# A change to a kernel

A Trainium2 kernel in Tile for eight cores. Each change is traced through the code before it is run; then its result is given, and at the end why.

## The inputs

From the reference program:

~~~python
D_MODEL = 1024
BATCH = 1
SEQ = 1024
DEPTH = 1
CHUNK = 64
EPS = 1e-6
GLA_HEADS = 4
GLA_DK = 128
GLA_DV = 128
GLA_LOWRANK = 16
GLA_TAU = 16.0
GLA_QK = GLA_HEADS * GLA_DK
GLA_V = GLA_HEADS * GLA_DV
SGU_GROUPS = 4
SGU_GROUP_DIM = 128
SGU_BLOCK = 128
SGU_W = SGU_GROUPS * SGU_GROUP_DIM
PEER_HEADS = 8
PEER_DKEY = 256
PEER_NKEYS = 128
PEER_TOPK = 16
PEER_EXPERTS = PEER_NKEYS * PEER_NKEYS
PEER_TOKEN_BLOCK = 128
IN_COLS = (GLA_QK, GLA_QK, GLA_V, GLA_V, GLA_LOWRANK, SGU_W, SGU_W, D_MODEL, D_MODEL)
IN_WIDTH = sum(IN_COLS)
kernel_name = "hybrid_gla_sgu_peer_block"
_drawn_inputs = setup_float32
def setup_float32(seed: int = 0) -> dict:
    key = jax.random.key(0)
    ks = jax.random.split(key, 24)
    f32 = jnp.float32
    L, D = DEPTH, D_MODEL
    nrm = lambda k, shape, scale: jax.random.normal(k, shape, f32) * scale
    return {
        "x": jax.random.normal(ks[0], (BATCH, SEQ, D), f32),
        "norm1_g": 1.0 + nrm(ks[1], (L, D), 0.02),
        "w_in": nrm(ks[2], (L, D, IN_WIDTH), D ** -0.5),
        "w_gate_up": nrm(ks[3], (L, GLA_LOWRANK, GLA_QK), GLA_LOWRANK ** -0.5),
        "b_gate": 1.0 + nrm(ks[4], (L, GLA_QK), 0.1),
        "gla_norm_g": 1.0 + nrm(ks[5], (L, GLA_V), 0.02),
        "sgu_ln_g": 1.0 + nrm(ks[6], (L, SGU_W), 0.02),
        "sgu_ln_b": nrm(ks[7], (L, SGU_W), 0.02),
        "sgu_w": nrm(ks[8], (L, SGU_GROUPS, SGU_BLOCK, SGU_BLOCK), 0.5 * SGU_BLOCK ** -0.5),
        "sgu_b": 1.0 + nrm(ks[9], (L, SGU_GROUPS, SGU_BLOCK), 0.02),
        "w_branch_a": nrm(ks[10], (L, GLA_V, D), GLA_V ** -0.5),
        "w_branch_b": nrm(ks[11], (L, SGU_W, D), SGU_W ** -0.5),
        "w_out": nrm(ks[12], (L, D, D), D ** -0.5),
        "norm2_g": 1.0 + nrm(ks[13], (L, D), 0.02),
        "peer_wq": nrm(ks[14], (L, D, PEER_HEADS * PEER_DKEY), D ** -0.5),
        "peer_k1": nrm(ks[15], (L, PEER_NKEYS, PEER_DKEY // 2), (PEER_DKEY // 2) ** -0.5),
        "peer_k2": nrm(ks[16], (L, PEER_NKEYS, PEER_DKEY // 2), (PEER_DKEY // 2) ** -0.5),
        "peer_u": nrm(ks[17], (L, PEER_EXPERTS, D), D ** -0.5),
        "peer_v": nrm(ks[18], (L, PEER_EXPERTS, D), PEER_HEADS ** -0.5),
        "final_g": 1.0 + nrm(ks[19], (D,), 0.02),
    }
def setup_float32(seed=0):
    import zlib
    import numpy as np
    out = dict(_drawn_inputs(seed))
    spreads = {}
    factors = {'gla_norm_g': 64.664,
     'sgu_ln_g': 140.776,
     'sgu_ln_b': 138.804,
     'sgu_b': 65.345,
     'final_g': 22.737,
     'norm2_g': 20.09}
    for name, (base, spread) in spreads.items():
        noise = np.random.default_rng([zlib.crc32(name.encode()), seed]).standard_normal(out[name].shape)
        drawn = base * np.exp(spread * noise) if base else spread * noise
        out[name] = __import__('jax').numpy.asarray(drawn.astype(out[name].dtype))
    for name, factor in factors.items():
        out[name] = (out[name] * factor).astype(out[name].dtype)
    return out
def setup_inputs():
    return {k: jnp.asarray(v).astype(jnp.bfloat16) for k, v in setup_float32(0).items()}
~~~

## The kernel

This version passes the check below.

~~~python
import numpy as np
import concourse.bass as bass
import concourse.tile as tile
from concourse import mybir
from concourse.kernels.custom_comms.mesh import (
    tile_mesh_allgather_device,
    tile_mesh_alltoall_device,
)
F32 = mybir.dt.float32
F16 = mybir.dt.float16
BF16 = mybir.dt.bfloat16
I32 = mybir.dt.int32
ACT = mybir.ActivationFunctionType
OP = mybir.AluOpType
AX = mybir.AxisListType
GROUPS = [list(range(8))]
EPS = 1e-6
TB = 16
def input_shard_spec():
    eight = ("core_a", "core_b", "hbm")
    return {
        "x": (None, eight, None),
        "peer_u": (None, eight, None),
        "peer_v": (None, eight, None),
    }
def kernel(tc, ins, outs):
    nc = tc.nc
    out = outs[0]
    V, S, G, T = nc.vector, nc.scalar, nc.gpsimd, nc.tensor
    c16 = np.zeros((128, 258), np.float16)
    c16[:, :128] = np.eye(128)
    s_i, t_i = np.meshgrid(np.arange(128), np.arange(128), indexing="ij")
    c16[:, 128:256] = (s_i > t_i) & (s_i // 64 == t_i // 64)
    c16[:64, 256] = 1
    c16[64:, 257] = 1
    c16_d = nc.inline_tensor(c16, name="const16")
    rk = np.zeros((8, 16), np.float32)
    for r in range(8):
        rk[r, :r] = 1
        rk[r, 8:] = 1 - rk[r, :8]
    rk_d = nc.inline_tensor(rk, name="rank_masks")
    with (
        tc.sbuf_pool(name="keep", bufs=1) as keep,
        tc.sbuf_pool(name="wts", bufs=5) as wts,
        tc.sbuf_pool(name="utp", bufs=2) as utp,
        tc.psum_pool(name="mm", bufs=6) as mm,
        tc.psum_pool(name="tp", bufs=2) as tp,
    ):
        def bank(shape=(128, 512), name="bank"):
            return mm.tile(list(shape), F32, name=name, tag="mm")
        def tbank(shape, dt, name="tb"):
            return tp.tile(list(shape), dt, name=name, tag="tp")
        def rsqrt_of(pool, ss, n, w, name):
            r = pool.tile([128, w], F32, name=name)
            G.tensor_scalar(r[:], ss, 1.0 / n, EPS, OP.mult, OP.add)
            G.tensor_tensor(r[:], r[:], mhalf[:, :w], OP.pow)
            return r
        x_sb = keep.tile([128, 1024], BF16, name="x_sb")
        nc.sync.dma_start(out=x_sb[:], in_=ins["x"][0, :, :])
        cst = keep.tile([128, 258], F16, name="cst")
        nc.sync.dma_start(out=cst[:], in_=c16_d[:, :])
        id16 = cst[:, 0:128]
        mask16 = cst[:, 128:256]
        cm16 = cst[:, 256:258]
        w_in = ins["w_in"][0, :, :].rearrange("(k p) c -> p k c", p=128)
        def load_w(src, name):
            t = wts.tile([128, 8, 512], BF16, name=name, tag="w")
            nc.sync.dma_start(out=t[:], in_=src)
            return t
        w_alr = keep.tile([128, 8, 16], BF16, name="w_alr")
        nc.sync.dma_start(out=w_alr[:], in_=w_in[:, :, 2048:2064])
        w_k = load_w(w_in[:, :, 512:1024], "w_k")
        w_v = load_w(w_in[:, :, 1024:1536], "w_v")
        w_q = load_w(w_in[:, :, 0:512], "w_q")
        vecs = keep.tile([24, 128], BF16, name="vecs")
        G.dma_start(out=vecs[0:8, :], in_=ins["norm1_g"][0, :].rearrange("(k p) -> k p", p=128))
        G.dma_start(out=vecs[8:16, :], in_=ins["norm2_g"][0, :].rearrange("(k p) -> k p", p=128))
        G.dma_start(out=vecs[16:20, :], in_=ins["gla_norm_g"][0, :].rearrange("(k p) -> k p", p=128))
        G.dma_start(out=vecs[20:24, :], in_=ins["sgu_ln_g"][0, :].rearrange("(k p) -> k p", p=128))
        wgu = keep.tile([17, 512], BF16, name="wgu")
        G.dma_start(out=wgu[0:16, :], in_=ins["w_gate_up"][0, :, :])
        G.dma_start(out=wgu[16:17, :], in_=ins["b_gate"][0:1, :])
        k12 = keep.tile([128, 2, 128], BF16, name="k12")
        G.dma_start(out=k12[:, 0, :], in_=ins["peer_k1"][0, :, :])
        G.dma_start(out=k12[:, 1, :], in_=ins["peer_k2"][0, :, :])
        ws_nat = keep.tile([128, 4, 128], BF16, name="ws_nat")
        G.dma_start(out=ws_nat[:], in_=ins["sgu_w"][0, :, :, :].rearrange("g i j -> i g j"))
        lb = keep.tile([2, 512], BF16, name="lb")
        G.memset(lb[:], 1.0)
        G.dma_start(out=lb[0:1, :], in_=ins["sgu_ln_b"][0:1, :])
        rb = keep.tile([2, 512], BF16, name="rb")
        G.dma_start(out=rb[1:2, :], in_=ins["sgu_b"][0:1, :, :].rearrange("o g i -> o (g i)"))
        gf = keep.tile([128, 1024], BF16, name="gf")
        G.dma_start(out=gf[:], in_=ins["final_g"][:].partition_broadcast(128))
        pid = nc.sync.partition_id()
        pm = keep.tile([128, 16], F32, name="pm")
        nc.sync.dma_start(out=pm[:], in_=rk_d[bass.ds(pid, 1), :].partition_broadcast(128))
        mhalf = keep.tile([128, 8], F32, name="mhalf")
        V.memset(mhalf[:], -0.5)
        idb = keep.tile([128, 128], BF16, name="idb")
        V.tensor_copy(idb[:], id16)
        ones16 = keep.tile([128, 1], BF16, name="ones16")
        V.memset(ones16[:], 1.0)
        h_sb = keep.tile([128, 1024], F32, name="h_sb")
        n2T = keep.tile([128, 8, 128], F16, name="n2T")
        kT = keep.tile([128, 2, 128], BF16, name="kT")
        vT = keep.tile([128, 24], F32, name="vT")
        ptv = tbank([128, 24], BF16)
        T.transpose(ptv[:], vecs[:], idb[0:24, 0:24])
        V.tensor_copy(vT[:], ptv[:])
        g1T, g2T, ggT, glT = vT[:, 0:8], vT[:, 8:16], vT[:, 16:20], vT[:, 20:24]
        with tc.sbuf_pool(name="s1", bufs=1) as s1:
            junk = s1.tile([128, 1024], F32, name="junk")
            ss1 = s1.tile([128, 1], F32, name="ss1")
            S.activation(junk[:], x_sb[:], ACT.Square, accum_out=ss1[:])
            r1 = rsqrt_of(s1, ss1[:], 1024.0, 1, "r1")
            n1 = s1.tile([128, 1024], F16, name="n1")
            V.tensor_scalar(n1[:], x_sb[:], r1[:], None, OP.mult)
            n1T = s1.tile([128, 8, 128], F16, name="n1T")
            ptn = tbank([128, 8, 128], F16)
            for k in range(8):
                T.transpose(ptn[:, k, :], n1[:, k * 128:(k + 1) * 128], id16)
            V.tensor_tensor(n1T[:], ptn[:], g1T.unsqueeze(2).to_broadcast([128, 8, 128]), OP.mult)
            def proj_row(w, name):
                p = bank(name=name)
                for k in range(8):
                    T.matmul(p[:], n1T[:, k, :], w[:, k, :], start=(k == 0), stop=(k == 7))
                return p
            def proj_col(w, name):
                p = bank((128, 4, 128), name=name)
                for j in range(4):
                    for k in range(8):
                        T.matmul(p[:, j, :], w[:, k, j * 128:(j + 1) * 128], n1T[:, k, :],
                                 start=(k == 0), stop=(k == 7))
                return p
            pal = bank((16, 128), name="pal")
            for k in range(8):
                T.matmul(pal[:], w_alr[:, k, :], n1T[:, k, :], start=(k == 0), stop=(k == 7))
            alT = s1.tile([17, 128], F16, name="alT")
            V.memset(alT[:], 1.0)
            V.tensor_copy(alT[0:16, :], pal[:])
            pz = bank(name="pz")
            T.matmul(pz[:], alT[:], wgu[:], start=True, stop=True)
            az = s1.tile([128, 512], F32, name="az")
            S.activation(az[:], pz[:], ACT.Abs)
            S.activation(az[:], az[:], ACT.Exp, scale=-1.0)
            S.activation(az[:], az[:], ACT.Ln, bias=1.0)
            la = s1.tile([128, 512], F16, name="la")
            V.scalar_tensor_tensor(la[:], pz[:], 0.0, az[:], OP.min, OP.subtract)
            pD = bank(name="pD")
            T.matmul(pD[:], mask16, la[:], start=True, stop=True)
            eD = s1.tile([128, 512], F32, name="eD")
            S.activation(eD[:], pD[:], ACT.Exp, scale=1.0 / 16.0)
            ptot = bank((128, 4, 2), name="ptot")
            for hh in range(4):
                T.matmul(ptot[:, hh, :], la[:, hh * 128:(hh + 1) * 128], cm16, start=True, stop=True)
            dec = s1.tile([128, 4, 2], F32, name="dec")
            S.activation(dec[:], ptot[:], ACT.Exp, scale=1.0 / 16.0)
            pk = proj_row(w_k, "pk")
            kd = s1.tile([128, 512], F16, name="kd")
            V.tensor_tensor(kd[:], pk[:], eD[:], OP.mult)
            pv = proj_row(w_v, "pv")
            v16 = s1.tile([128, 512], F16, name="v16")
            S.activation(v16[:], pv[:], ACT.Copy)
            kv = []
            for c in range(2):
                p = bank((128, 4, 128), name="pkv")
                for hh in range(4):
                    T.matmul(p[:, hh, :], kd[c * 64:(c + 1) * 64, hh * 128:(hh + 1) * 128],
                             v16[c * 64:(c + 1) * 64, hh * 128:(hh + 1) * 128], start=True, stop=True)
                t = s1.tile([128, 4, 128], F32, name=f"kv{c}")
                if c == 0:
                    S.activation(t[:], p[:], ACT.Copy)
                else:
                    V.tensor_copy(t[:], p[:])
                kv.append(t)
            gs = s1.tile([128, 516], F16, name="gs")
            gall = s1.tile([128, 8, 516], F16, name="gall")
            for hh in range(4):
                V.scalar_tensor_tensor(gs[:, hh * 128:(hh + 1) * 128], kv[0][:, hh, :], dec[:, hh, 1:2],
                                       kv[1][:, hh, :], OP.mult, OP.add)
            V.tensor_tensor(gs[:, 512:516], dec[:, :, 0], dec[:, :, 1], OP.mult)
            tile_mesh_allgather_device(tc, gall[:], gs[:], "R p f -> S p R f", replica_groups=GROUPS)
            pq = proj_col(w_q, "pq")
            qTa = s1.tile([128, 4, 128], F16, name="qTa")
            S.activation(qTa[:], pq[:], ACT.Copy, scale=128.0 ** -0.5)
            w_sv = load_w(w_in[:, :, 2576:3088], "w_sv")
            w_su = load_w(w_in[:, :, 2064:2576], "w_su")
            w_r = load_w(w_in[:, :, 1536:2048], "w_r")
            w_ga = [load_w(w_in[:, :, 3088 + 512 * i:3600 + 512 * i], f"w_ga{i}") for i in range(2)]
            w_gb = [load_w(w_in[:, :, 4112 + 512 * i:4624 + 512 * i], f"w_gb{i}") for i in range(2)]
            wsT = s1.tile([128, 4, 128], BF16, name="wsT")
            ptw = tbank([128, 4, 128], BF16)
            for g in range(4):
                T.transpose(ptw[:, g, :], ws_nat[:, g, :], idb[:])
            V.tensor_copy(wsT[:], ptw[:])
            V.memset(wsT[64:128, :, 0:64], 0.0)
            prw = bank((1, 512), name="prw")
            T.matmul(prw[:], ones16[:], wsT[:].rearrange("p g i -> p (g i)"), start=True, stop=True)
            V.tensor_copy(rb[0:1, :], prw[:])
            pp2 = bank((128, 4, 128), name="pp2")
            for g in range(4):
                sl = slice(g * 128, (g + 1) * 128)
                T.matmul(pp2[:, g, :], lb[:, sl], rb[:, sl], start=True, stop=True)
            p2 = s1.tile([128, 4, 128], F32, name="p2")
            V.tensor_copy(p2[:], pp2[:])
            ptk = tbank([128, 2, 128], BF16)
            for i in range(2):
                T.transpose(ptk[:, i, :], k12[:, i, :], idb[:])
            V.tensor_copy(kT[:], ptk[:])
            psv = proj_row(w_sv, "psv")
            svg = s1.tile([128, 512], F32, name="svg")
            S.activation(svg[:], psv[:], ACT.Gelu_apprx_tanh)
            bst = s1.tile([128, 6], F32, name="bst")
            V.bn_stats(bst[:], svg[:])
            mv = s1.tile([128, 2], F32, name="mv")
            V.bn_aggr(mv[:], bst[:])
            rsv = rsqrt_of(s1, mv[:, 1:2], 1.0, 1, "rsv")
            z16 = s1.tile([128, 512], F16, name="z16")
            V.tensor_scalar(z16[:], svg[:], mv[:, 0:1], rsv[:], OP.subtract, OP.mult)
            psu = proj_col(w_su, "psu")
            sug = s1.tile([128, 4, 128], F32, name="sug")
            S.activation(sug[:], psu[:], ACT.Gelu_apprx_tanh)
            pm1 = bank((128, 4, 128), name="pm1")
            for g in range(4):
                T.matmul(pm1[:, g, :], z16[:, g * 128:(g + 1) * 128], wsT[:, g, :], start=True, stop=True)
            ybT = s1.tile([128, 4, 128], F16, name="ybT")
            ytmp = s1.tile([128, 4, 128], F32, name="ytmp")
            for g in range(4):
                V.scalar_tensor_tensor(ytmp[:, g, :], pm1[:, g, :], glT[:, g:g + 1], p2[:, g, :], OP.mult, OP.add)
            G.tensor_tensor(ybT[:], ytmp[:], sug[:], OP.mult)
            pr = proj_row(w_r, "pr")
            thr = s1.tile([128, 512], F32, name="thr")
            S.activation(thr[:], pr[:], ACT.Tanh, scale=0.5)
            rsl = s1.tile([128, 512], F32, name="rsl")
            V.scalar_tensor_tensor(rsl[:], thr[:], 1.0, pr[:], OP.add, OP.mult)
            tha = s1.tile([128, 8, 128], F16, name="tha")
            thb = s1.tile([128, 8, 128], F16, name="thb")
            for dst, ws in ((tha, w_ga), (thb, w_gb)):
                for i in range(2):
                    p = proj_col(ws[i], "pg")
                    S.activation(dst[:, 4 * i:4 * i + 4, :], p[:], ACT.Tanh, scale=0.5)
            def load_w4(src, name):
                t = wts.tile([128, 4, 1024], BF16, name=name, tag="w")
                nc.sync.dma_start(out=t[:], in_=src.rearrange("(k p) c -> p k c", p=128))
                return t
            wa = load_w4(ins["w_branch_a"][0, :, :], "wa")
            wb = load_w4(ins["w_branch_b"][0, :, :], "wb")
            wo = [load_w4(ins["w_out"][0, 512 * i:512 * i + 512, :], f"wo{i}") for i in range(2)]
            gdec = gall[:, :, 512:516]
            am = s1.tile([128, 8, 4], F32, name="am")
            V.tensor_tensor(am[:], gdec, pm[:, 0:8].unsqueeze(2).to_broadcast([128, 8, 4]), OP.mult)
            V.tensor_tensor(am[:], am[:], pm[:, 8:16].unsqueeze(2).to_broadcast([128, 8, 4]), OP.add)
            Lm = s1.tile([128, 7, 512], F16, name="Lm")
            for r in range(7):
                G.tensor_scalar(Lm[:, r, :], gall[:, r, 0:512], pm[:, r:r + 1], None, OP.mult)
            st = s1.tile([128, 4, 128], F32, name="st")
            V.tensor_copy(st[:], Lm[:, 0, :].rearrange("p (h d) -> p h d", h=4))
            for r in range(1, 7):
                for hh in range(4):
                    V.scalar_tensor_tensor(st[:, hh, :], st[:, hh, :], am[:, r, hh:hh + 1],
                                           Lm[:, r, hh * 128:(hh + 1) * 128], OP.mult, OP.add)
            sc = []
            prev = st
            for c in range(2):
                cur = s1.tile([128, 4, 128], F16, name=f"sc{c}")
                for hh in range(4):
                    V.scalar_tensor_tensor(kv[c][:, hh, :], prev[:, hh, :], dec[:, hh, c:c + 1],
                                           kv[c][:, hh, :], OP.mult, OP.add)
                S.activation(cur[:], kv[c][:], ACT.Copy)
                sc.append(cur)
                prev = kv[c]
            po = bank((128, 4, 128), name="po")
            for c in range(2):
                for hh in range(4):
                    T.matmul(po[c * 64:(c + 1) * 64, hh, :], qTa[:, hh, c * 64:(c + 1) * 64], sc[c][:, hh, :],
                             start=True, stop=True)
            sso = s1.tile([128, 4], F32, name="sso")
            for hh in range(4):
                S.activation(junk[:, hh * 128:(hh + 1) * 128], po[:, hh, :], ACT.Square, accum_out=sso[:, hh:hh + 1])
            ro = rsqrt_of(s1, sso[:], 128.0, 4, "ro")
            ya = s1.tile([128, 512], F16, name="ya")
            for hh in range(4):
                V.scalar_tensor_tensor(ya[:, hh * 128:(hh + 1) * 128], po[:, hh, :], ro[:, hh:hh + 1],
                                       rsl[:, hh * 128:(hh + 1) * 128], OP.mult, OP.mult)
            pty = tbank([128, 4, 128], F16)
            for hh in range(4):
                T.transpose(pty[:, hh, :], ya[:, hh * 128:(hh + 1) * 128], id16)
            yaT = s1.tile([128, 4, 128], F16, name="yaT")
            V.scalar_tensor_tensor(yaT[:], pty[:], 0.5, ggT.unsqueeze(2).to_broadcast([128, 4, 128]), OP.mult, OP.mult)
            mT = s1.tile([128, 8, 128], F16, name="mT")
            for i in range(2):
                pb = bank((128, 4, 128), name="pb")
                pa = bank((128, 4, 128), name="pa")
                for (p, w, y) in ((pb, wb, ybT), (pa, wa, yaT)):
                    for j in range(4):
                        for k in range(4):
                            c0 = (4 * i + j) * 128
                            T.matmul(p[:, j, :], w[:, k, c0:c0 + 128], y[:, k, :], start=(k == 0), stop=(k == 3))
                mb = s1.tile([128, 4, 128], F32, name="mb")
                V.scalar_tensor_tensor(mb[:], thb[:, 4 * i:4 * i + 4, :], 1.0, pb[:], OP.add, OP.mult)
                ma = s1.tile([128, 4, 128], F32, name="ma")
                V.scalar_tensor_tensor(ma[:], tha[:, 4 * i:4 * i + 4, :], 1.0, pa[:], OP.add, OP.mult)
                V.tensor_tensor(mT[:, 4 * i:4 * i + 4, :], ma[:], mb[:], OP.add)
            ss2 = s1.tile([128, 2], F32, name="ss2")
            for i in range(2):
                p = bank(name="ph")
                for k in range(8):
                    T.matmul(p[:], mT[:, k, :], wo[k // 4][:, k % 4, i * 512:(i + 1) * 512], start=(k == 0), stop=(k == 7))
                V.scalar_tensor_tensor(h_sb[:, i * 512:(i + 1) * 512], p[:], 0.5, x_sb[:, i * 512:(i + 1) * 512],
                                       OP.mult, OP.add)
                S.activation(junk[:, 0:512], h_sb[:, i * 512:(i + 1) * 512], ACT.Square, accum_out=ss2[:, i:i + 1])
            ss2s = s1.tile([128, 1], F32, name="ss2s")
            V.tensor_tensor(ss2s[:], ss2[:, 0:1], ss2[:, 1:2], OP.add)
            r2 = rsqrt_of(s1, ss2s[:], 1024.0, 1, "r2")
            n2 = s1.tile([128, 1024], F16, name="n2")
            V.tensor_scalar(n2[:], h_sb[:], r2[:], None, OP.mult)
            ptn = tbank([128, 8, 128], F16)
            for k in range(8):
                T.transpose(ptn[:, k, :], n2[:, k * 128:(k + 1) * 128], id16)
            V.tensor_tensor(n2T[:], ptn[:], g2T.unsqueeze(2).to_broadcast([128, 8, 128]), OP.mult)
        with (
            tc.sbuf_pool(name="pe", bufs=1) as pe,
        ):
            nall = pe.tile([128, 8, 8, 128], F16, name="nall", tag="nall")
            tile_mesh_allgather_device(tc, nall[:].rearrange("p r k t -> p r (k t)"),
                                       n2T[:].rearrange("p k t -> p (k t)"), "R p f -> S p R f",
                                       replica_groups=GROUPS)
            Hg = pe.tile([128, 16, 1024], BF16, name="Hg")
            grecv = [pe.tile([128, 8, 16, 64], F16, name=f"grecv{i}", tag=f"gr{i}") for i in range(2)]
            wq = ins["peer_wq"][0, :, :].rearrange("(k p) c -> p k c", p=128)
            qT = keep.tile([128, 16, 128], F16, name="qT")
            for i in range(4):
                w = load_w(wq[:, :, 512 * i:512 * i + 512], "w_q2")
                p = bank((128, 4, 128), name="pqq")
                for j in range(4):
                    for k in range(8):
                        T.matmul(p[:, j, :], w[:, k, j * 128:(j + 1) * 128], n2T[:, k, :], start=(k == 0), stop=(k == 7))
                S.activation(qT[:, 4 * i:4 * i + 4, :], p[:], ACT.Copy)
            tk_cm = tc.sbuf_pool(name="tk", bufs=1)
            tk = tk_cm.__enter__()
            iota128 = tk.tile([128, 128], I32, name="iota128")
            G.iota(iota128[:], [[1, 128]], base=0, channel_multiplier=0)
            iota256 = tk.tile([128, 256], I32, name="iota256")
            G.iota(iota256[:], [[1, 256]], base=0, channel_multiplier=0)
            iotaA = tk.tile([128, 16, 128], F16, name="iotaA")
            G.iota(iotaA[:], [[1, 16], [0, 128]], base=0, channel_multiplier=0, allow_small_or_imprecise_dtypes=True)
            iotaJ = tk.tile([128, 128, TB], F16, name="iotaJ")
            G.iota(iotaJ[:], [[1, 128], [0, TB]], base=0, channel_multiplier=0, allow_small_or_imprecise_dtypes=True)
            semb = tk.tile([128, 16, 128], I32, name="semb", tag="big8")
            for b in range(4):
                p = bank((128, 4, 128), name="ps")
                for j in range(4):
                    hs = 4 * b + j
                    T.matmul(p[:, j, :], qT[:, hs, :], kT[:, hs % 2, :], start=True, stop=True)
                V.scalar_tensor_tensor(semb[:, 4 * b:4 * b + 4, :], p[:].bitcast(I32), -128,
                                       iota128[:].unsqueeze(1).to_broadcast([128, 4, 128]),
                                       OP.bitwise_and, OP.bitwise_or)
            vtop = tk.tile([128, 16, 16], F32, name="vtop")
            for hs in range(16):
                row = semb[:, hs, :].bitcast(F32)
                V.max(vtop[:, hs, 0:8], row)
                V.match_replace(row, vtop[:, hs, 0:8], row, -3.0e38)
                V.max(vtop[:, hs, 8:16], row)
            itop = tk.tile([128, 16, 16], I32, name="itop")
            V.tensor_scalar(itop[:], vtop[:].bitcast(I32), 127, None, OP.bitwise_and)
            itopf = tk.tile([128, 16, 16], F16, name="itopf")
            V.tensor_copy(itopf[:], itop[:])
            cand = tk.tile([128, 8, 16, 16], F32, name="cand", tag="big8")
            vt = vtop[:].rearrange("p (h s) a -> p h s a", s=2)
            for hd in range(8):
                V.tensor_tensor(cand[:, hd, :, :], vt[:, hd, 0, :].unsqueeze(2).to_broadcast([128, 16, 16]),
                                vt[:, hd, 1, :].unsqueeze(1).to_broadcast([128, 16, 16]), OP.add)
            cnd = cand[:].rearrange("p h a b -> p h (a b)")
            V.scalar_tensor_tensor(cnd.bitcast(I32), cnd.bitcast(I32), -256,
                                   iota256[:].unsqueeze(1).to_broadcast([128, 8, 256]),
                                   OP.bitwise_and, OP.bitwise_or)
            pv16 = tk.tile([128, 8, 16], F32, name="pv16")
            for hd in range(8):
                row = cnd[:, hd, :]
                V.max(pv16[:, hd, 0:8], row)
                V.match_replace(row, pv16[:, hd, 0:8], row, -3.0e38)
                V.max(pv16[:, hd, 8:16], row)
            pick = tk.tile([128, 3, 128], F16, name="pick")
            ex = tk.tile([128, 8, 16], F32, name="ex")
            V.tensor_tensor(ex[:], pv16[:], pv16[:, :, 0:1].to_broadcast([128, 8, 16]), OP.subtract)
            S.activation(ex[:], ex[:], ACT.Exp)
            zs = tk.tile([128, 8], F32, name="zs")
            V.tensor_reduce(zs[:], ex[:], AX.X, OP.add)
            V.reciprocal(zs[:], zs[:])
            V.tensor_tensor(pick[:, 2, :].rearrange("p (h k) -> p h k", h=8), ex[:],
                            zs[:].unsqueeze(2).to_broadcast([128, 8, 16]), OP.mult)
            pos = tk.tile([128, 2, 128], I32, name="pos")
            pvi = pv16[:].rearrange("p h k -> p (h k)").bitcast(I32)
            V.tensor_scalar(pos[:, 0, :], pvi, 240, 4, OP.bitwise_and, OP.logical_shift_right)
            V.tensor_scalar(pos[:, 1, :], pvi, 15, None, OP.bitwise_and)
            posf = tk.tile([128, 2, 128], F16, name="posf")
            V.tensor_copy(posf[:], pos[:])
            itf = itopf[:].rearrange("p (h s) a -> p h s a", s=2)
            for s in range(2):
                eq = tk.tile([128, 16, 128], F16, name="eq", tag="big8")
                V.tensor_tensor(eq[:], iotaA[:], posf[:, s, :].unsqueeze(1).to_broadcast([128, 16, 128]), OP.is_equal)
                for hd in range(8):
                    V.tensor_tensor(eq[:, :, hd * 16:hd * 16 + 16], eq[:, :, hd * 16:hd * 16 + 16],
                                    itf[:, hd, s, :].unsqueeze(2).to_broadcast([128, 16, 16]), OP.mult)
                with nc.allow_low_precision("one nonzero term, an integer below 128"):
                    V.tensor_reduce(pick[:, s, :], eq[:].rearrange("p a m -> p m a"), AX.X, OP.add)
            ptp = tbank([128, 3, 128], F16)
            for i in range(3):
                T.transpose(ptp[:, i, :], pick[:, i, :], id16)
            pickT = tk.tile([128, 3, 128], F16, name="pickT")
            V.tensor_copy(pickT[:], ptp[:])
            for half in range(2):
                gsend = pe.tile([128, 128, 64], F16, name="gsend", tag="gs")
                for tb in range(half * 64, half * 64 + 64, TB):
                    L = tk.tile([128, 128, TB], F16, name="L", tag="L", bufs=2)
                    R = tk.tile([128, 128, TB], F16, name="R", tag="R", bufs=2)
                    def pb_(i):
                        return pickT[:, i, tb:tb + TB].unsqueeze(1).to_broadcast([128, 128, TB])
                    V.tensor_tensor(L[:], iotaJ[:], pb_(0), OP.is_equal)
                    V.tensor_tensor(R[:], iotaJ[:], pb_(1), OP.is_equal)
                    V.tensor_tensor(R[:], R[:], pb_(2), OP.mult)
                    for t4 in range(0, TB, 4):
                        p = bank((128, 4, 128), name="pg4")
                        for u in range(4):
                            T.matmul(p[:, u, :], R[:, :, t4 + u], L[:, :, t4 + u], start=True, stop=True)
                        o = tb - half * 64 + t4
                        S.activation(gsend[:, :, o:o + 4], p[:].rearrange("p u i -> p i u"), ACT.Copy)
                tile_mesh_alltoall_device(tc, grecv[half][:].rearrange("p r i t -> p r (i t)"),
                                          gsend[:].rearrange("p (s i) t -> p s (i t)", s=8),
                                          replica_groups=GROUPS)
            tk_cm.__exit__(None, None, None)
            u_src = ins["peer_u"][0, :, :].rearrange("(i p) d -> p i d", p=128)
            for c in range(4):
                u_nat = wts.tile([128, 4, 1024], BF16, name="u_nat", tag="w")
                nc.sync.dma_start(out=u_nat[:], in_=u_src[:, 4 * c:4 * c + 4, :])
                for ii in range(4):
                    i = 4 * c + ii
                    ptu = tbank([128, 8, 128], BF16)
                    for k in range(8):
                        T.transpose(ptu[:, k, :], u_nat[:, ii, k * 128:(k + 1) * 128], idb[:])
                    uT = utp.tile([128, 8, 128], BF16, name="uT")
                    V.tensor_copy(uT[:], ptu[:])
                    for nt in range(2):
                        p = bank(name="pH")
                        for k in range(8):
                            T.matmul(p[:], uT[:, k, :], nall[:, 4 * nt:4 * nt + 4, k, :], start=(k == 0), stop=(k == 7))
                        S.activation(Hg[:, i, nt * 512:(nt + 1) * 512], p[:], ACT.Gelu_apprx_tanh)
            v_src = ins["peer_v"][0, :, :].rearrange("(i p) d -> p i d", p=128)
            v_sb = []
            for c in range(4):
                t = wts.tile([128, 4, 1024], BF16, name="v_sb", tag="w")
                nc.sync.dma_start(out=t[:], in_=v_src[:, 4 * c:4 * c + 4, :])
                v_sb.append(t)
            for i in range(16):
                hv = Hg[:, i, :].rearrange("p (r t) -> p r t", r=8)
                for half in range(2):
                    V.tensor_tensor(hv[:, :, half * 64:half * 64 + 64], hv[:, :, half * 64:half * 64 + 64],
                                    grecv[half][:, :, i, :], OP.mult)
            psend = pe.tile([128, 8, 1024], BF16, name="psend", tag="nall")
            for t in range(8):
                for d in range(2):
                    p = bank(name="pV")
                    for i in range(16):
                        T.matmul(p[:], Hg[:, i, t * 128:(t + 1) * 128], v_sb[i // 4][:, i % 4, d * 512:(d + 1) * 512],
                                 start=(i == 0), stop=(i == 15))
                    if d == 0:
                        V.tensor_copy(psend[:, t, d * 512:(d + 1) * 512], p[:])
                    else:
                        S.activation(psend[:, t, d * 512:(d + 1) * 512], p[:], ACT.Copy)
            precv = pe.tile([128, 8, 1024], BF16, name="precv", tag="gr0")
            tile_mesh_alltoall_device(tc, precv[:], psend[:], replica_groups=GROUPS)
            ssf = keep.tile([128, 2], F32, name="ssf")
            post = pe.tile([128, 2048], F32, name="post", tag="gs")
            hf = post[:, 0:1024]
            junk2 = post[:, 1024:1536]
            fin = post[:, 1536:2048].bitcast(BF16)
            for d in range(2):
                sl = slice(d * 512, (d + 1) * 512)
                p = bank(name="pR")
                for r in range(8):
                    T.matmul(p[:], idb[:], precv[:, r, sl], start=(r == 0), stop=(r == 7))
                V.tensor_tensor(hf[:, sl], p[:], h_sb[:, sl], OP.add)
                S.activation(junk2, hf[:, sl], ACT.Square, accum_out=ssf[:, d:d + 1])
            ssfs = keep.tile([128, 1], F32, name="ssfs")
            V.tensor_tensor(ssfs[:], ssf[:, 0:1], ssf[:, 1:2], OP.add)
            rf = rsqrt_of(keep, ssfs[:], 1024.0, 1, "rf")
            V.scalar_tensor_tensor(fin, hf, rf[:], gf[:], OP.mult, OP.mult)
            fall = pe.tile([128, 8, 1024], BF16, name="fall", tag="gr1")
            tile_mesh_allgather_device(tc, fall[:], fin, "R p f -> S p R f", replica_groups=GROUPS)
            nc.sync.dma_start(out=out[0, :, :].rearrange("(r p) d -> p r d", p=128), in_=fall[:])
~~~

## The check

Each version is built for the chip and then run in the instruction-level simulator with its race detector on. The run must end, and the outputs must be finite and agree with the reference within bounds. A version can fail by a data race, a semaphore race, a deadlock, NaN or inf, wrong values, a read of memory that it has not written, or a refusal by the build. The simulator fills memory that was never written with NaN and refuses most reads of bytes that still belong to an earlier tile. Tile gives a tile its slot at its first write; tiles of one tag take their slots in the order in which the code first writes them, while other ready work may be reordered; a deadlock over slots is found when the kernel is built.

## Change 1, to the kernel above

~~~diff
--- before.py
+++ after.py
@@ -38,6 +38,10 @@
     for r in range(8):
         rk[r, :r] = 1
         rk[r, 8:] = 1 - rk[r, :8]
+    selm = np.zeros((128, 240), np.float32)
+    for p in range(128):
+        selm[p, 112 + p % 16] = 1
+    sel_d = nc.inline_tensor(selm.astype(mybir.dt.np(BF16)), name="token_select")
     rk_d = nc.inline_tensor(rk, name="rank_masks")
     with (
         tc.sbuf_pool(name="keep", bufs=1) as keep,
@@ -58,7 +62,7 @@
         x_sb = keep.tile([128, 1024], BF16, name="x_sb")
         nc.sync.dma_start(out=x_sb[:], in_=ins["x"][0, :, :])
         cst = keep.tile([128, 258], F16, name="cst")
-        nc.sync.dma_start(out=cst[:], in_=c16_d[:, :])
+        S.dma_start(out=cst[:], in_=c16_d[:, :])
         id16 = cst[:, 0:128]
         mask16 = cst[:, 128:256]
         cm16 = cst[:, 256:258]
@@ -69,32 +73,34 @@
             return t
         w_alr = keep.tile([128, 8, 16], BF16, name="w_alr")
         nc.sync.dma_start(out=w_alr[:], in_=w_in[:, :, 2048:2064])
+        vecs = keep.tile([24, 128], BF16, name="vecs")
+        S.dma_start(out=vecs[0:8, :], in_=ins["norm1_g"][0, :].rearrange("(k p) -> k p", p=128))
+        S.dma_start(out=vecs[8:16, :], in_=ins["norm2_g"][0, :].rearrange("(k p) -> k p", p=128))
+        S.dma_start(out=vecs[16:20, :], in_=ins["gla_norm_g"][0, :].rearrange("(k p) -> k p", p=128))
+        S.dma_start(out=vecs[20:24, :], in_=ins["sgu_ln_g"][0, :].rearrange("(k p) -> k p", p=128))
+        wgu = keep.tile([17, 512], BF16, name="wgu")
+        S.dma_start(out=wgu[0:16, :], in_=ins["w_gate_up"][0, :, :])
+        S.dma_start(out=wgu[16:17, :], in_=ins["b_gate"][0:1, :])
+        S.preload_act_table_set("natural_log_exp_and_others")
         w_k = load_w(w_in[:, :, 512:1024], "w_k")
         w_v = load_w(w_in[:, :, 1024:1536], "w_v")
-        w_q = load_w(w_in[:, :, 0:512], "w_q")
-        vecs = keep.tile([24, 128], BF16, name="vecs")
-        G.dma_start(out=vecs[0:8, :], in_=ins["norm1_g"][0, :].rearrange("(k p) -> k p", p=128))
-        G.dma_start(out=vecs[8:16, :], in_=ins["norm2_g"][0, :].rearrange("(k p) -> k p", p=128))
-        G.dma_start(out=vecs[16:20, :], in_=ins["gla_norm_g"][0, :].rearrange("(k p) -> k p", p=128))
-        G.dma_start(out=vecs[20:24, :], in_=ins["sgu_ln_g"][0, :].rearrange("(k p) -> k p", p=128))
-        wgu = keep.tile([17, 512], BF16, name="wgu")
-        G.dma_start(out=wgu[0:16, :], in_=ins["w_gate_up"][0, :, :])
-        G.dma_start(out=wgu[16:17, :], in_=ins["b_gate"][0:1, :])
-        k12 = keep.tile([128, 2, 128], BF16, name="k12")
-        G.dma_start(out=k12[:, 0, :], in_=ins["peer_k1"][0, :, :])
-        G.dma_start(out=k12[:, 1, :], in_=ins["peer_k2"][0, :, :])
-        ws_nat = keep.tile([128, 4, 128], BF16, name="ws_nat")
-        G.dma_start(out=ws_nat[:], in_=ins["sgu_w"][0, :, :, :].rearrange("g i j -> i g j"))
-        lb = keep.tile([2, 512], BF16, name="lb")
-        G.memset(lb[:], 1.0)
-        G.dma_start(out=lb[0:1, :], in_=ins["sgu_ln_b"][0:1, :])
-        rb = keep.tile([2, 512], BF16, name="rb")
-        G.dma_start(out=rb[1:2, :], in_=ins["sgu_b"][0:1, :, :].rearrange("o g i -> o (g i)"))
-        gf = keep.tile([128, 1024], BF16, name="gf")
-        G.dma_start(out=gf[:], in_=ins["final_g"][:].partition_broadcast(128))
         pid = nc.sync.partition_id()
         pm = keep.tile([128, 16], F32, name="pm")
         nc.sync.dma_start(out=pm[:], in_=rk_d[bass.ds(pid, 1), :].partition_broadcast(128))
+        w_q = load_w(w_in[:, :, 0:512], "w_q")
+        ws_nat = keep.tile([128, 4, 128], BF16, name="ws_nat")
+        nc.sync.dma_start(out=ws_nat[:], in_=ins["sgu_w"][0, :, :, :].rearrange("g i j -> i g j"))
+        lb = keep.tile([2, 512], BF16, name="lb")
+        V.memset(lb[:], 1.0)
+        nc.sync.dma_start(out=lb[0:1, :], in_=ins["sgu_ln_b"][0:1, :])
+        rb = keep.tile([2, 512], BF16, name="rb")
+        nc.sync.dma_start(out=rb[1:2, :], in_=ins["sgu_b"][0:1, :, :].rearrange("o g i -> o (g i)"))
+        w_sv = load_w(w_in[:, :, 2576:3088], "w_sv")
+        k12 = keep.tile([128, 2, 128], BF16, name="k12")
+        nc.sync.dma_start(out=k12[:, 0, :], in_=ins["peer_k1"][0, :, :])
+        nc.sync.dma_start(out=k12[:, 1, :], in_=ins["peer_k2"][0, :, :])
+        w_su = load_w(w_in[:, :, 2064:2576], "w_su")
+        gf = keep.tile([128, 1024], BF16, name="gf")
         mhalf = keep.tile([128, 8], F32, name="mhalf")
         V.memset(mhalf[:], -0.5)
         idb = keep.tile([128, 128], BF16, name="idb")
@@ -112,7 +118,7 @@
         with tc.sbuf_pool(name="s1", bufs=1) as s1:
             junk = s1.tile([128, 1024], F32, name="junk")
             ss1 = s1.tile([128, 1], F32, name="ss1")
-            S.activation(junk[:], x_sb[:], ACT.Square, accum_out=ss1[:])
+            V.scalar_tensor_tensor(junk[:], x_sb[:], 1.0, x_sb[:], OP.mult, OP.mult, accum_out=ss1[:])
             r1 = rsqrt_of(s1, ss1[:], 1024.0, 1, "r1")
             n1 = s1.tile([128, 1024], F16, name="n1")
             V.tensor_scalar(n1[:], x_sb[:], r1[:], None, OP.mult)
@@ -184,8 +190,6 @@
             pq = proj_col(w_q, "pq")
             qTa = s1.tile([128, 4, 128], F16, name="qTa")
             S.activation(qTa[:], pq[:], ACT.Copy, scale=128.0 ** -0.5)
-            w_sv = load_w(w_in[:, :, 2576:3088], "w_sv")
-            w_su = load_w(w_in[:, :, 2064:2576], "w_su")
             w_r = load_w(w_in[:, :, 1536:2048], "w_r")
             w_ga = [load_w(w_in[:, :, 3088 + 512 * i:3600 + 512 * i], f"w_ga{i}") for i in range(2)]
             w_gb = [load_w(w_in[:, :, 4112 + 512 * i:4624 + 512 * i], f"w_gb{i}") for i in range(2)]
@@ -241,25 +245,28 @@
                     p = proj_col(ws[i], "pg")
                     S.activation(dst[:, 4 * i:4 * i + 4, :], p[:], ACT.Tanh, scale=0.5)
             def load_w4(src, name):
-                t = wts.tile([128, 4, 1024], BF16, name=name, tag="w")
+                t = s1.tile([128, 4, 1024], BF16, name=name)
                 nc.sync.dma_start(out=t[:], in_=src.rearrange("(k p) c -> p k c", p=128))
                 return t
             wa = load_w4(ins["w_branch_a"][0, :, :], "wa")
             wb = load_w4(ins["w_branch_b"][0, :, :], "wb")
             wo = [load_w4(ins["w_out"][0, 512 * i:512 * i + 512, :], f"wo{i}") for i in range(2)]
+            nc.sync.dma_start(out=gf[:], in_=ins["final_g"][:].partition_broadcast(128))
             gdec = gall[:, :, 512:516]
             am = s1.tile([128, 8, 4], F32, name="am")
             V.tensor_tensor(am[:], gdec, pm[:, 0:8].unsqueeze(2).to_broadcast([128, 8, 4]), OP.mult)
             V.tensor_tensor(am[:], am[:], pm[:, 8:16].unsqueeze(2).to_broadcast([128, 8, 4]), OP.add)
-            Lm = s1.tile([128, 7, 512], F16, name="Lm")
-            for r in range(7):
-                G.tensor_scalar(Lm[:, r, :], gall[:, r, 0:512], pm[:, r:r + 1], None, OP.mult)
+            cf = s1.tile([128, 8, 4], F32, name="cf")
+            V.memset(cf[:, 6:7, :], 1.0)
+            for r in range(5, -1, -1):
+                V.tensor_tensor(cf[:, r, :], cf[:, r + 1, :], am[:, r + 1, :], OP.mult)
+            V.tensor_tensor(cf[:, 0:7, :], cf[:, 0:7, :], pm[:, 0:7].unsqueeze(2).to_broadcast([128, 7, 4]), OP.mult)
             st = s1.tile([128, 4, 128], F32, name="st")
-            V.tensor_copy(st[:], Lm[:, 0, :].rearrange("p (h d) -> p h d", h=4))
-            for r in range(1, 7):
-                for hh in range(4):
-                    V.scalar_tensor_tensor(st[:, hh, :], st[:, hh, :], am[:, r, hh:hh + 1],
-                                           Lm[:, r, hh * 128:(hh + 1) * 128], OP.mult, OP.add)
+            for hh in range(4):
+                V.tensor_scalar(st[:, hh, :], gall[:, 0, hh * 128:(hh + 1) * 128], cf[:, 0, hh:hh + 1], None, OP.mult)
+                for r in range(1, 7):
+                    V.scalar_tensor_tensor(st[:, hh, :], gall[:, r, hh * 128:(hh + 1) * 128], cf[:, r, hh:hh + 1],
+                                           st[:, hh, :], OP.mult, OP.add)
             sc = []
             prev = st
             for c in range(2):
@@ -320,7 +327,7 @@
                 T.transpose(ptn[:, k, :], n2[:, k * 128:(k + 1) * 128], id16)
             V.tensor_tensor(n2T[:], ptn[:], g2T.unsqueeze(2).to_broadcast([128, 8, 128]), OP.mult)
         with (
-            tc.sbuf_pool(name="pe", bufs=1) as pe,
+            tc.sbuf_pool(name="pe", bufs=1, reuse_waits="tile") as pe,
         ):
             nall = pe.tile([128, 8, 8, 128], F16, name="nall", tag="nall")
             tile_mesh_allgather_device(tc, nall[:].rearrange("p r k t -> p r (k t)"),
@@ -337,7 +344,7 @@
                     for k in range(8):
                         T.matmul(p[:, j, :], w[:, k, j * 128:(j + 1) * 128], n2T[:, k, :], start=(k == 0), stop=(k == 7))
                 S.activation(qT[:, 4 * i:4 * i + 4, :], p[:], ACT.Copy)
-            tk_cm = tc.sbuf_pool(name="tk", bufs=1)
+            tk_cm = tc.sbuf_pool(name="tk", bufs=1, reuse_waits="tile")
             tk = tk_cm.__enter__()
             iota128 = tk.tile([128, 128], I32, name="iota128")
             G.iota(iota128[:], [[1, 128]], base=0, channel_multiplier=0)
@@ -440,7 +447,10 @@
                     for k in range(8):
                         T.transpose(ptu[:, k, :], u_nat[:, ii, k * 128:(k + 1) * 128], idb[:])
                     uT = utp.tile([128, 8, 128], BF16, name="uT")
-                    V.tensor_copy(uT[:], ptu[:])
+                    if i < 10:
+                        S.activation(uT[:], ptu[:], ACT.Copy)
+                    else:
+                        V.tensor_copy(uT[:], ptu[:])
                     for nt in range(2):
                         p = bank(name="pH")
                         for k in range(8):
@@ -457,35 +467,45 @@
                 for half in range(2):
                     V.tensor_tensor(hv[:, :, half * 64:half * 64 + 64], hv[:, :, half * 64:half * 64 + 64],
                                     grecv[half][:, :, i, :], OP.mult)
-            psend = pe.tile([128, 8, 1024], BF16, name="psend", tag="nall")
-            for t in range(8):
-                for d in range(2):
-                    p = bank(name="pV")
-                    for i in range(16):
-                        T.matmul(p[:], Hg[:, i, t * 128:(t + 1) * 128], v_sb[i // 4][:, i % 4, d * 512:(d + 1) * 512],
-                                 start=(i == 0), stop=(i == 15))
-                    if d == 0:
-                        V.tensor_copy(psend[:, t, d * 512:(d + 1) * 512], p[:])
-                    else:
-                        S.activation(psend[:, t, d * 512:(d + 1) * 512], p[:], ACT.Copy)
-            precv = pe.tile([128, 8, 1024], BF16, name="precv", tag="gr0")
-            tile_mesh_alltoall_device(tc, precv[:], psend[:], replica_groups=GROUPS)
+            sel = pe.tile([128, 240], BF16, name="sel")
+            nc.sync.dma_start(out=sel[:], in_=sel_d[:, :])
+            psend = pe.tile([128, 8, 1024], BF16, name="psend", tag="gs")
+            precv = pe.tile([128, 8, 1024], BF16, name="precv", tag="nall")
+            fall = pe.tile([128, 8, 1024], BF16, name="fall", tag="gr0")
             ssf = keep.tile([128, 2], F32, name="ssf")
-            post = pe.tile([128, 2048], F32, name="post", tag="gs")
+            ssfs = keep.tile([128, 1], F32, name="ssfs")
+            post = pe.tile([128, 2048], F32, name="post", tag="gr1")
             hf = post[:, 0:1024]
             junk2 = post[:, 1024:1536]
             fin = post[:, 1536:2048].bitcast(BF16)
-            for d in range(2):
-                sl = slice(d * 512, (d + 1) * 512)
-                p = bank(name="pR")
-                for r in range(8):
-                    T.matmul(p[:], idb[:], precv[:, r, sl], start=(r == 0), stop=(r == 7))
-                V.tensor_tensor(hf[:, sl], p[:], h_sb[:, sl], OP.add)
-                S.activation(junk2, hf[:, sl], ACT.Square, accum_out=ssf[:, d:d + 1])
-            ssfs = keep.tile([128, 1], F32, name="ssfs")
-            V.tensor_tensor(ssfs[:], ssf[:, 0:1], ssf[:, 1:2], OP.add)
-            rf = rsqrt_of(keep, ssfs[:], 1024.0, 1, "rf")
-            V.scalar_tensor_tensor(fin, hf, rf[:], gf[:], OP.mult, OP.mult)
-            fall = pe.tile([128, 8, 1024], BF16, name="fall", tag="gr1")
-            tile_mesh_allgather_device(tc, fall[:], fin, "R p f -> S p R f", replica_groups=GROUPS)
-            nc.sync.dma_start(out=out[0, :, :].rearrange("(r p) d -> p r d", p=128), in_=fall[:])
+            out_t = out[0, :, :].rearrange("(r p) d -> p r d", p=128)
+            def reduce_quarter(q):
+                rows = slice(32 * q, 32 * q + 32)
+                for d in range(2):
+                    sl = slice(d * 512, (d + 1) * 512)
+                    p = tbank([128, 512], F32, name="pR")
+                    for e in range(2):
+                        g = 2 * q + e
+                        T.matmul(p[:], sel[:, 112 - 16 * g:240 - 16 * g], precv[:, g, sl], start=(e == 0), stop=(e == 1))
+                    V.tensor_tensor(hf[rows, sl], p[rows, :], h_sb[rows, sl], OP.add)
+                    S.activation(junk2[rows, :], hf[rows, sl], ACT.Square, accum_out=ssf[rows, d:d + 1])
+                V.tensor_tensor(ssfs[rows, :], ssf[rows, 0:1], ssf[rows, 1:2], OP.add)
+                rf = keep.tile([128, 1], F32, name=f"rf{q}")
+                G.tensor_scalar(rf[rows, :], ssfs[rows, :], 1.0 / 1024.0, EPS, OP.mult, OP.add)
+                G.tensor_tensor(rf[rows, :], rf[rows, :], mhalf[rows, 0:1], OP.pow)
+                V.scalar_tensor_tensor(fin[rows, :], hf[rows, :], rf[rows, :], gf[rows, :], OP.mult, OP.mult)
+                tile_mesh_allgather_device(tc, fall[rows, :, :], fin[rows, :], "R p f -> S p R f", replica_groups=GROUPS)
+                nc.sync.dma_start(out=out_t[rows, :, :], in_=fall[rows, :, :])
+            for g in range(8):
+                ps = [bank(name=f"pV{d}") for d in range(2)]
+                for i in range(16):
+                    lhs = Hg[:, i, :].rearrange("p (r t) -> p r t", r=8)[:, :, 16 * g:16 * g + 16]
+                    for d in range(2):
+                        T.matmul(ps[d][:], lhs, v_sb[i // 4][:, i % 4, d * 512:(d + 1) * 512],
+                                 start=(i == 0), stop=(i == 15))
+                V.tensor_copy(psend[:, g, 0:512], ps[0][:])
+                S.activation(psend[:, g, 512:1024], ps[1][:], ACT.Copy)
+                tile_mesh_alltoall_device(tc, precv[:, g, :], psend[:, g, :], "R (S p) f -> S (R p) f",
+                                          replica_groups=GROUPS)
+                if g % 2:
+                    reduce_quarter(g // 2)
~~~

### Trace

1. Hunks in order.
 - Constants: `selm`/`sel_d`, [128, 240] in BF16.
 - Prologue: `cst`, `vecs` and `wgu` loads go to the S queue, a table preload is added, and `ws_nat`, `lb`, `rb`, `k12` and `gf` go to sync. `w_sv` and `w_su` load early under tag "w"; the memset of `lb` moves to V.
 - `ss1` now comes from a V instruction with `accum_out`.
 - `load_w4` uses pool s1 in place of tag "w", and `gf` is loaded after it.
 - `Lm` is replaced by coefficients `cf`.
 - Pools pe and tk get `reuse_waits="tile"`.
 - `uT` is copied by S for i < 10.
 - Tail: new `sel`; tags are reassigned (psend gs, precv nall, fall gr0, post gr1); eight all-to-alls, and four quarter reductions each with its own all-gather and store.

2. Tag "w", 5 slots. First writes run w_k, w_v, w_q, w_sv, w_su, filling slots 0 to 4. The sixth, w_r, needs w_k's slot, freed by the `pk` matmuls. Those need `n1T`, hence x_sb, cst, vecs and `mhalf`, none queued behind w_r. w_ga0 takes w_v's slot, w_ga1 w_q's, w_gb0 w_sv's, w_gb1 w_su's. Does a sync-queue load wait on something issued later on that queue? w_sv's readers need `ws_nat`, `lb` and `rb` at most, all before w_r in the text. There is no cycle. The last five "w" tiles before the PEER stage no longer include wa, wb, wo, so w_q2 follows w_r and the gates, all of which have been read.

3. Moved DMAs. None casts: norm vectors, `w_gate_up`, `b_gate`, keys and `final_g` are BF16 into BF16 tiles. The Trainium skill's DMA page ties only cast and accumulate to GpSimd, so the S and sync queues are legal. `gf` is written before its only reader, `fin`. `lb` row 0 is overwritten by DMA after `V.memset(lb[:], 1.0)`, a write-after-write inside one tile that Tile orders.

4. `V.scalar_tensor_tensor(junk[:], x_sb[:], 1.0, x_sb[:], OP.mult, OP.mult, accum_out=ss1[:])`. Elementwise this is x². Both inputs are in SBUF with the same start quadrant, and `ss1` is F32. Is the accumulated value a sum? The builder's reduce operator is not printed; a sum matches the use, but this remains an unseen point.

5. Space in s1 grows by 4 × 8192 bytes and `cf`'s 128, less Lm's 7168. Listing s1: about 64 KB of earlier tiles without Lm, plus 32,768, about 97 KB. Beside keep (about 21 KB), wts (40,960) and utp (4096) this is about 163 KB, far below 208 KiB. In the later phase pe holds nall 16,384, Hg 32,768, grecv 32,768, gs 16,384 and sel 480, that is 98,784. tk holds about 40,992; keep, wts and utp about 66,240. The sum is 206,016 against about 212,800, with growth of under 600 bytes. It fits. The four `load_w4` tiles carry distinct names, as `kv0` and `kv1` do, and those two live together in a one-buffer pool; so names separate tags.

6. State coefficients. The old recurrence is st = st·am[r] + L[r], so L[r] carries the product of am[r+1..6]. New: cf[6] = 1; r=5 gives am[6]; r=3 gives am[6]am[5]am[4]; r=0 gives am[6]…am[1]. The mask pm[0:7] is then applied. For rank 0, all seven are 0 and st = 0, as before. cf row 7 is never written: is it read? The product uses `cf[:, 0:7, :]` and the sum r = 0..6, so no. `cf[:, r, hh:hh+1]` is a [128, 1] F32 scalar.

7. `uT` by S: a PSUM BF16 read to SBUF. The skill's PSUM page lets ScalarE read any dtype there. utp rotation is unchanged.

8. gs: gsend, gsend, psend; psend's first write waits for the half-1 exchange to finish reading. nall → precv: the last nall reads are the `pH` matmuls, which precede every finished `pV` product through Hg. gr0: grecv[0] is last read by the Hg multiplies, then fall. gr1: grecv[1], then post, 8192 bytes in a 16,384-byte slot. No later tile's writer is needed to free an earlier one, so no slot cycle appears. Peers write precv and fall remotely; whether each core signals readiness after the old tile is released lies in the helper and in Tile, not printed. `reuse_waits="tile"` is likewise unseen.

9. sel is a new tag opened in pe after tk closed. Is a late tag allowed? qT in keep is created while pe is open, so pools grow that way already.

10. Group g. `lhs` takes columns (r, 16g..16g+15): 8 × 16 = 128 columns, dim 0 still partitions. Output row r·16+t is token 16g+t of core r. First trip g=0: tokens 0–15; g=3: 48–63; g=7: 112–127. `ps` holds two mm banks, each group confined to its own bank, so the interleaved start flags do not clear each other. The exchange "R (S p) f -> S (R p) f" sends rows 16S..16S+15 to core S, placed at 16R. Thus precv[16R+t, g] is R's partial for local token 16g+t.

11. Selection. Window `sel[:, 112 - 16 * g:240 - 16 * g]` is 128 wide; at g=0 it is 112:240, at g=7 it is 0:128, both in bounds. The one at column 112+p%16 falls at 16g+p%16. At g=0 that is rows 0–15; at g=3, 48–63; at g=7, 112–127. Summing over p with equal p%16 adds the eight senders. In quarter q, e=0 starts and writes every row, with zeros outside its 16; e=1 adds the next 16. Rows 32q..32q+31 are complete, matching `rows`. All 128 partitions of precv[:, g] are written before reading, so no NaN enters through a zero weight.

12. Does quarter 0 read unwritten precv? It is called at g=1 and reads g = 0, 1; quarter 3 at g=7 reads 6, 7. Each follows its exchange.

13. Quarter arithmetic. p is a 2 KiB tp bank, so mm 6 plus tp 2 still makes eight. V reads `p[rows]` with h_sb on the same rows: one PSUM input, start partitions 0, 32, 64, 96 shared by all operands, so no two SBUF inputs start in different quadrants. The G steps are elementwise on 32 partitions in SBUF. `rf{q}` has four names in keep. junk2, ssf, hf and fin are written and read only on `rows`. Does the second half's square overwrite something needed? junk2 is never read.

14. Gather and store. fall[rows, r] receives core r's rows; `out_t[rows, :, :]` maps p to row r·128+p. Four quarters cover 0–127 once, so every output row is stored. Every core issues its sixteen collectives in the same text order; nothing printed makes one wait on a later one.

15. Weighing. The count, index, tag and legality checks close. What stays open is unseen builder behaviour: the accumulate operator, the reuse-waits mode and the partition-stacking exchange. The riskiest new access is the remote write of precv[:, g, :] over nall's bytes; on the printed lines the `pH` matmuls are the last readers of nall, and whether each core signals readiness after them is not printed. The forecast is a pass.

Verdict before the run: it passes the check (chance of passing: 80 in 100).

### Result

The version was refused by the build.

~~~text
AssertionError: matmul: the stationary operand (lhsT) lowers to [[16384, 128], [128, 8], [1, 16]], which must be a [K, M] pattern with exactly one free dimension (got 3 dims including the partition dim); slice or rearrange lhsT so its free dims merge (the compiler back end: "RHS AP can only have one free dimension")
~~~

## Trying a fix

The message's `lhsT` is `lhs` in the group loop, with i = 0 and g = 0. Its partition pair is [16384, 128], since `Hg` has 16·1024 elements per partition. The slice `[:, :, 16 * g:16 * g + 16]` leaves [128, 8] over r and [1, 16] over t. Runs of 16 do not meet across a step of 128, so they cannot merge. The change's `lhs` line set this off; the old slice was contiguous. A repair that keeps this grouping and keeps `lhs` as the stationary operand has to supply the same 128 columns at one uniform step. If position 8u+g of each core holds token 16g+u, group g is every eighth column, as 128r+8u+g = 8(16r+u)+g. The order must enter at `n2T`: `nall`, `qT`, the picks and `grecv` inherit it, while `h_sb` keeps natural rows. The `sel` windows already have one free dimension.

~~~diff
--- before.py
+++ after.py
@@ -326,5 +326,8 @@
             for k in range(8):
                 T.transpose(ptn[:, k, :], n2[:, k * 128:(k + 1) * 128], id16)
-            V.tensor_tensor(n2T[:], ptn[:], g2T.unsqueeze(2).to_broadcast([128, 8, 128]), OP.mult)
+            for k in range(8):
+                V.tensor_scalar(n2T[:, k, :].rearrange("p (u g) -> p g u", g=8),
+                                ptn[:, k, :].rearrange("p (g u) -> p g u", g=8),
+                                g2T[:, k:k + 1], None, OP.mult)
         with (
             tc.sbuf_pool(name="pe", bufs=1, reuse_waits="tile") as pe,
@@ -500,5 +503,5 @@
                 ps = [bank(name=f"pV{d}") for d in range(2)]
                 for i in range(16):
-                    lhs = Hg[:, i, :].rearrange("p (r t) -> p r t", r=8)[:, :, 16 * g:16 * g + 16]
+                    lhs = Hg[:, i, :].rearrange("p (m s) -> p m s", s=8)[:, :, g]
                     for d in range(2):
                         T.matmul(ps[d][:], lhs, v_sb[i // 4][:, i % 4, d * 512:(d + 1) * 512],
~~~

The operand becomes one free pair, [8, 128], the same kind as `R[:, :, t4 + u]`, which already builds with step 16. Its rows are still (r, u) for token 16g+u, so the exchange, `sel` and the quarters stand. Every step between `n2T` and `Hg` works per token, so the order cancels. No tile or byte is added. The risk is a second fault hidden so far, in the stacked exchanges, the partition-sliced gathers or the reuse of slots. Chance of passing: 77 in 100.

The patched version passed the check.

The pass confirms that one uniform step in the stationary operand is accepted and that the new token order agrees with the reference; the patched version was not run on a chip. The patch cures the fault. It gives up the single write of `n2T` for eight. "The order must enter at `n2T`" is too strong: the write of `Hg` and its multiply by `grecv` could carry the order as well.

## Why change 1 failed

The rule comes from the message: a stationary operand is a [K, M] pattern whose free dimensions merge into one. Two free dimensions with counts above 1 merge only where the outer step equals the inner count times the inner step. Before the change, the `pV` matmuls took `Hg[:, i, t * 128:(t + 1) * 128]`, all tokens of one core and a single run, so the rule was never tested there.

On a chip. The build refuses this version, so no program exists and nothing reaches a chip.

The trace in hindsight. Step 10 went wrong. It wrote "`lhs` takes columns (r, 16g..16g+15): 8 × 16 = 128 columns, dim 0 still partitions" and stopped at the column count. It assumed that any 128 columns can serve as a stationary operand. Writing out the [step, count] pairs at that point would have shown two free dimensions. The kernel offered a comparison: `R[:, :, t4 + u]` also steps over a wider tile, but an integer index leaves it a single free dimension.

Step 15 repeated the error with "legality checks close" and named the remote write to `precv` as the riskiest access.

The slot order in step 2 holds. The index work on the exchange rows, `sel` and the output rows in steps 10 to 14 also agrees with the code, and the patched version keeps those lines.

To carry over. When a change slices a matmul's stationary operand by a new grouping, write its [step, count] pairs and check that the free dimensions merge into one; the right number of columns is not enough.
